# A change to a kernel

A Trainium2 kernel in Tile. Each change is traced through the code before it is run; then its result is given, and at the end why.

## The inputs

From the reference program:

~~~python
D_MODEL = 1024
BATCH = 1
SEQ = 512
DEPTH = 1
HEAD_DIM = 64
NSA_HEADS = 8
NSA_KV_HEADS = 2
SWA_HEADS = 8
SWA_KV_HEADS = 2
CMP_BLOCK = 32
CMP_STRIDE = 16
CMP_HIDDEN = 256
SLC_BLOCK = 64
N_SELECT = 16
NSA_WINDOW = 512
SWA_WINDOW = 128
Q_BLOCK = 128
RMS_EPS = 1e-6
NEG = -1e30
BIG = 1e30
NSA_WIDTH = NSA_HEADS * HEAD_DIM
SWA_WIDTH = SWA_HEADS * HEAD_DIM
KV_NSA = NSA_KV_HEADS * HEAD_DIM
KV_SWA = SWA_KV_HEADS * HEAD_DIM
SPLIT_SIZES = (NSA_WIDTH, 2 * KV_NSA, 2 * KV_NSA, 2 * KV_NSA, 3 * NSA_HEADS, NSA_WIDTH,
               SWA_WIDTH, 2 * KV_SWA, SWA_WIDTH, 2 * D_MODEL)
D_IN = sum(SPLIT_SIZES)
DEPTH_2 = 2
N_MIXERS = 2
N_A = (DEPTH_2 + 1) // 2
N_B = DEPTH_2 // 2
N_META = 16
EXPAND = 2
E_CONV = EXPAND * D_MODEL
CONV_WIDTH = 3
E_MLSTM = EXPAND * D_MODEL
N_HEADS = 4
DV = E_MLSTM // N_HEADS
DK = DV // 2
QK = N_HEADS * DK
CHUNK = 64
_drawn_inputs = setup_inputs
def setup_inputs(seed=0):
    out = dict(first_inputs(seed))
    for name, value in second_inputs(seed + 1).items():
        if name != "x":
            out[name + "_2"] = value
    return out
def setup_inputs(seed=0):
    import zlib
    import numpy as np
    out = dict(_drawn_inputs(seed))
    spreads = {}
    factors = {'b_ada': 2.928, 'pe_cmp_k': 45.209, 'pe_cmp_v': 8.0, 'mlstm_head_norm_w_2': 4.69}
    for name, (base, spread) in spreads.items():
        noise = np.random.default_rng([zlib.crc32(name.encode()), seed]).standard_normal(out[name].shape)
        drawn = base * np.exp(spread * noise) if base else spread * noise
        out[name] = __import__('jax').numpy.asarray(drawn.astype(out[name].dtype))
    for name, factor in factors.items():
        out[name] = (out[name] * factor).astype(out[name].dtype)
    return out
~~~

## The kernel

This version passes the check below. Parts that the changes do not touch are left out, as marked.

~~~python
from contextlib import ExitStack, contextmanager
import numpy as np
import concourse.bass as bass
import concourse.tile as tile
from concourse import mybir
from concourse._compat import with_exitstack
from concourse.masks import make_identity
F32 = mybir.dt.float32
F32R = mybir.dt.float32r
AF = mybir.ActivationFunctionType
OP = mybir.AluOpType
PSUM = bass.MemoryType.PSUM
S = 512
D = 1024
KT = 8
META = 16
T = S + META
EPS = 1e-6
BIG = 1e30
SLOPES = [2.0 ** -(h + 1) for h in range(8)]
NTYPE_COLS = 384
ORDER = (3, 2, 1, 0)
FILL = 1e6
HALF = T // 2
V_C, V_GPRE, V_GPOST, V_NW0, V_NW1, V_FIN = 0, 8, 16, 24, 32, 40
V_BADA = 48
V_CONV = 72
V_HN = 120
NV = 136
class View:
    __slots__ = ("tile", "steps", "arr", "_reach")
    def __init__(self, tile, steps, arr):
        self.tile, self.steps, self.arr, self._reach = tile, steps, arr, None
    def _with(self, step, arr):
        return View(self.tile, self.steps + (step,), arr)
    @property
    def shape(self):
        return self.arr.shape
    def __getitem__(self, idx):
        return self._with(lambda t: t[idx], self.arr[idx])
    def bitcast(self, dt):
        return self._with(lambda t: t.bitcast(dt), self.arr)
    def to_broadcast(self, shape):
        return self._with(lambda t: t.to_broadcast(shape), np.broadcast_to(self.arr, shape))
    def rearrange(self, pattern, **sizes):
        left, right = (s.split() for s in pattern.replace("(", " ( ").replace(")", " ) ").split("->"))
        def groups(words):
            out, cur = [], None
            for w in words:
                if w == "(":
                    cur = []
                elif w == ")":
                    out.append(cur)
                    cur = None
                elif cur is None:
                    out.append([w])
                else:
                    cur.append(w)
            return out
        lg, rg = groups(left), groups(right)
        full, names = [], []
        for g, n in zip(lg, self.arr.shape):
            known = 1
            for w in g:
                known *= sizes.get(w, 1)
            for w in g:
                full.append(n if len(g) == 1 else sizes.get(w, n // known))
                names.append(w)
        arr = self.arr.reshape(full) if len(full) != self.arr.ndim else self.arr
        order = [names.index(w) for g in rg for w in g]
        arr = arr.transpose(order)
        shape, at = [], 0
        for g in rg:
            n = 1
            for _ in g:
                n *= arr.shape[at]
                at += 1
            shape.append(n)
        new = arr.reshape(shape) if len(shape) != arr.ndim else arr
        assert new.size == 0 or np.shares_memory(new, self.tile.base), pattern
        return self._with(lambda t: t.rearrange(pattern, **sizes), new)
# ... lines 82 to 96 left out
    def real(self):
        t = self.tile.bind()
        for s in self.steps:
            t = s(t)
        return t
class Tile(View):
    __slots__ = ("pool", "dtype", "name", "slot", "before", "ops", "writers", "readers", "bound", "base", "dims")
    def __init__(self, pool, shape, dtype, name, slot, before):
        n = 1
        for d in shape[1:]:
            n *= d
        self.base = np.zeros((128, n), np.int8)
        View.__init__(self, self, (), self.base[:shape[0]].reshape(shape))
        self.pool, self.dims, self.dtype, self.name, self.slot, self.before = pool, shape, dtype, name, slot, before
        self.ops, self.writers, self.readers, self.bound = [], [], [], None
    def bind(self):
        if self.bound is None:
            self.bound = self.pool.real.tile(list(self.dims), self.dtype, name=self.slot, tag=self.slot)
        return self.bound
class Pool:
    def __init__(self, real):
        self.real, self.tags, self.count = real, {}, 0
    def tile(self, shape, dtype, name=None, tag=None, bufs=1):
        if tag is None:
            self.count += 1
            return Tile(self, list(shape), dtype, name, f"{name}_{self.count}", None)
        ring = self.tags.setdefault(tag, [0, [None] * bufs])
        k = ring[0] % bufs
        ring[0] += 1
        t = Tile(self, list(shape), dtype, name, f"{tag}_{k}", ring[1][k])
        ring[1][k] = t
        return t
# ... lines 129 to 131 left out
    def __init__(self, plan, name, real):
        self._plan, self._name, self._real = plan, name, real
    def __getattr__(self, method):
        def call(*args, **kw):
            self._plan.note(self._name, getattr(self._real, method), method, args, kw)
        return call
def _free(v):
    n = 1
    for d in v.shape[1:]:
        n *= d
    return n
class Plan:
    HOP = 0.2
    def __init__(self, nc):
        self.ops, self.free, self.dma_free, self.table = [], {}, 0.0, None
        self.prio = 0.0
        self.pe, self.dve = Engine(self, "PE", nc.tensor), Engine(self, "DVE", nc.vector)
        self.act, self.pool = Engine(self, "ACT", nc.scalar), Engine(self, "POOL", nc.gpsimd)
        self.sp = Engine(self, "SP", nc.sync)
        self.count = 0
# ... lines 152 to 199 left out
        def fn():
            call(*[v.real() if isinstance(v, View) else v for v in args],
                 **{k: v.real() if isinstance(v, View) else v for k, v in kw.items()})
        self.add(eng, fn, reads, writes, *self.cost(eng, method, out, args, kw, views))
    def add(self, eng, fn, reads, writes, dur, lat, table=None, nbytes=0):
# ... lines 205 to 210 left out
        def on(o):
            if o is not op:
                deps[id(o)] = o
# ... lines 214 to 249 left out
    def after(self, o, op):
        if o.eng == op.eng and not o.bytes:
            return o.end if op.eng == "PE" else o.end + o.lat
        return o.end + o.lat + self.HOP
    def flush(self):
# ... lines 255 to 259 left out
        def put(op):
            nonlocal n
            n += 1
            heapq.heappush(soon[op.eng], (op.ready, op.prio, n, op))
        for op in self.ops:
            if not op.wait:
                put(op)
        left = len(self.ops)
        while left:
# ... lines 269 to 297 left out
            for o in op.nexts:
                o.ready = max(o.ready, self.after(op, o))
                o.wait -= 1
                if not o.wait:
                    put(o)
            op.nexts = []
        self.ops = []
class Weights:
    def __init__(self, plan, pool, units, stages, parts):
        self.plan, self.pool, self.units = plan, pool, units
        self.stages, self.nparts = stages, parts
        self.loaded, self.done, self.used = 0, 0, 0
        self.stage, self.parts = {}, {}
        self.ahead = 2
    def load_to(self, n):
        while self.loaded < min(n, len(self.units)):
            ap, w = self.units[self.loaded]
            t = self.pool.tile([128, 1024], F32, name="wst", tag="wst", bufs=self.stages)
            self.plan.sp.dma_start(t[:, :w], ap)
            self.stage[self.loaded] = t
            self.loaded += 1
    def split_to(self, n, lo=None):
        n = min(n, len(self.units))
        while self.done < n:
# ... lines 322 to 325 left out
            hi = self.pool.tile([128, 1024], F32R, name="whi", tag="whi", bufs=self.nparts)
            lo_t = self.pool.tile([128, 1024], F32R, name="wlo", tag="wlo", bufs=self.nparts)
# ... lines 328 to 332 left out
    def get(self, ahead=None):
        i = self.used
        self.used += 1
        self.split_to(i + 1 + (self.ahead if ahead is None else ahead))
        return self.parts.pop(i)
class Banks:
    def __init__(self, pool):
        self.pool, self.at = pool, {}
    def __call__(self, shape=(128, 512), among=tuple(range(8))):
        n = self.at.get(among, 0)
        self.at[among] = n + 1
        b = among[n % len(among)]
        return self.pool.tile(list(shape), F32, name=f"bank{b}", tag=f"bank{b}")
def trunk(ctx, tc, a, out):
    nc = tc.nc
    plan = Plan(nc)
    V, A, G, PE, SP = plan.dve, plan.act, plan.pool, plan.pe, plan.sp
    def pool(stack, name, space=None):
        return Pool(stack.enter_context(tc.tile_pool(name=name, bufs=1, **({"space": space} if space else {}))))
    @contextmanager
    def phase():
        with ExitStack() as stack:
            yield stack
            plan.flush()
    units = []
    def add(name, n, w=1024):
        for i in (range(n) if isinstance(n, int) else n):
            units.append((a[name][i], w))
# ... lines 361 to 388 left out
    W = Weights(plan, wpool, units, 3, 3)
    def mm3(o, w, m, start, stop):
        PE.matmul(o, w[0], m[0], start=start, stop=False)
        PE.matmul(o, w[0], m[1], start=False, stop=False)
        PE.matmul(o, w[1], m[0], start=False, stop=stop)
    def kview(w, kt):
        return [t.rearrange("p (k c) -> p k c", k=kt) for t in w]
    def proj(ps, w, u, kt=KT, c=slice(0, 128)):
        for k in range(kt):
            mm3(ps, (w[0][:, k, c], w[1][:, k, c]), (u[0][:, k], u[1][:, k]), k == 0, k == kt - 1)
    x1 = const.tile([128, KT, T], F32, name="x1")
    vec = const.tile([128, NV], F32, name="vec")
# ... lines 401 to 403 left out
    ident = const.tile([128, 128], F32, name="ident")
    plan.add("POOL", lambda: make_identity(nc, ident.real()), [], [ident], 0.6, 0.1)
    ones = const.tile([128, 128], F32, name="ones")
    V.memset(ones, 1.0)
    epsc = const.tile([128, 1], F32, name="epsc")
    V.memset(epsc, EPS)
    warm = const.tile([128, 1], F32, name="warm")
    A.activation(warm, epsc, AF.Sqrt)
    Gc = const.tile([128, KT], F32, name="Gc")
    Sc = const.tile([128, KT], F32, name="Sc")
    Gg = const.tile([128, KT], F32, name="Gg")
    b1 = const.tile([128, KT], F32, name="b1")
    V.tensor_scalar(b1, vec[:, V_BADA + 8:V_BADA + 16], 1.0, 0.0, op0=OP.add, op1=OP.add)
    def stat_cols(ss, n0, n, r, among=tuple(range(8)), early=False):
        nt = (n + 127) // 128
        full = n // 128
        sums = ss if isinstance(ss, list) else [ss]
        pcs = [bank((128, 8), among) for _ in range(nt if early else 1)]
        steps = [(t, e) for e in range(len(sums)) for t in range(nt)] if early else \
            [(t, e) for t in range(nt) for e in range(len(sums))]
        for t, e in steps:
            w = min(128, n - 128 * t)
            PE.matmul(pcs[t % len(pcs)][:w, t:t + 1], sums[e][:, n0 + t * 128:n0 + t * 128 + w], ones[:, 0:1],
                      start=(e == 0), stop=(e == len(sums) - 1))
        if early:
            parts = [(min(128, n - 128 * t), slice(t, t + 1)) for t in range(nt)]
        else:
            parts = [(128, slice(0, full))] if full else []
            if nt > full:
                parts.append((n - 128 * full, slice(full, nt)))
        for w, c in parts:
            A.activation(r[:w, c], pcs[c.start % len(pcs)][:w, c], AF.Sqrt, bias=epsc[:w], scale=1.0 / D)
        for w, c in parts:
            V.reciprocal(r[:w, c], r[:w, c])
    def cols_bc(r, n, sb, outs, among=tuple(range(8))):
        nt = (n + 127) // 128
        pb = [bank(among=among), None]
        if n > 512:
            pb[1] = bank((128, 128), among)
        for t in range(nt):
            w = min(128, n - 128 * t)
            dg = sb.tile([128, 128], F32, name="dg", tag="dg", bufs=4)
            V.tensor_scalar(dg[:w, :w], ident[:w, :w], r[:w, t:t + 1], 0.0, op0=OP.mult, op1=OP.add)
            o = pb[0][:, t * 128:t * 128 + w] if t < 4 else pb[1][:, :w]
            PE.matmul(o, ones[:w], dg[:w, :w], start=True, stop=True)
        A.copy(outs[:, :min(n, 512)], pb[0][:, :min(n, 512)])
        if n > 512:
            A.copy(outs[:, 512:n], pb[1][:, :n - 512])
        return pb[0]
    upool = pool(ctx, "upool")
    uh = upool.tile([128, KT, T], F32R, name="uh")
    ul = upool.tile([128, KT, T], F32R, name="ul")
    hh, hl = uh[:, :, META:], ul[:, :, META:]
    def split_u(m, hs, vcol):
        A.activation(uh[:, m, hs], x1[:, m, hs], AF.Copy, scale=vec[:, vcol + m:vcol + m + 1])
        V.scalar_tensor_tensor(ul[:, m, hs], x1[:, m, hs], vec[:, vcol + m:vcol + m + 1], uh[:, m, hs].bitcast(F32),
                               op0=OP.mult, op1=OP.subtract)
    QS = upool.tile([128, 8, 2, S], F32R, name="qs")
    kvx = ExitStack()
    kvp = pool(kvx, "kvp")
    KH = {t: kvp.tile([128, 2, S], F32R, name="kh" + t) for t in "swb"}
    KL = {t: kvp.tile([128, S], F32R, name="kl" + t) for t in "swb"}
    vh = kvp.tile([128, 4, NTYPE_COLS], F32R, name="vh")
    vl = kvp.tile([128, 4, NTYPE_COLS], F32R, name="vl")
    gt = kvp.tile([128, 4, 24], F32, name="gt")
    KCH = kvp.tile([128, 2, 32], F32R, name="kch")
    KCL = kvp.tile([128, 2, 32], F32R, name="kcl")
    vch = kvp.tile([32, 128], F32R, name="vch")
    vcl = kvp.tile([32, 128], F32R, name="vcl")
    def evac_k(ps, kh, kl):
        for g in range(2):
            s = slice(64 * g, 64 * g + 64)
            o = slice(64 - 64 * g, 128 - 64 * g)
            A.copy(kh[s, g], ps[s])
            A.copy(kh[o, g], ps[s])
            V.tensor_tensor(kl[s], ps[s], kh[s, g].bitcast(F32), op=OP.subtract)
    def evac_q(ps, j):
        for g in range(2):
            s = slice(64 * g, 64 * g + 64)
            o = slice(64 - 64 * g, 128 - 64 * g)
            A.activation(QS[s, j, g], ps[s], AF.Copy, scale=-0.125)
            V.scalar_tensor_tensor(QS[o, j, g], ps[s], -0.125, QS[s, j, g].bitcast(F32), op0=OP.mult, op1=OP.subtract)
    def evac_raw(ps, t):
        V.memset(t[64:128, :, S - 16:], 0.0)
        for g in range(2):
            s = slice(64 * g, 64 * g + 64)
            A.copy(t[0:64, g], ps[s])
            V.tensor_copy(t[64:128, g, 0:S - 16], ps[s, 16:])
    cx = ExitStack()
    cp = pool(cx, "cp")
    Ak = [cp.tile([128, 2, S], F32, name=f"ak{i}") for i in range(2)]
    pe_t = cp.tile([128, 2, 16], F32, name="pe_t")
    w2t = cp.tile([128, 2, 2, 64], F32, name="w2t")
    SP.dma_start(pe_t, a["pe"])
    SP.dma_start(w2t, a["wc2"])
    with phase() as sx:
        sp = pool(sx, "sp")
        acc = [bank(among=(i,)) for i in range(6)]
        ss = sp.tile([128, S], F32, name="ss")
        rbc = sp.tile([128, S], F32, name="rbc")
        adas = {}
        def big(dt):
            return sp.tile([128, 2048], dt, name="ada", tag="ada", bufs=3)
        def ada_load(i, pieces=1):
            t = big(F32).rearrange("p (k c) -> p k c", k=KT)
            src = a["wada"][i].rearrange("p (k c) -> p k c", k=KT)
            n = KT // pieces
            for e in range(pieces):
                SP.dma_start(t[:, e * n:e * n + n], src[:, e * n:e * n + n])
            adas[i] = t
        def ada_mac(i, n=KT):
            t = adas.pop(i)
            m = [sp.tile([128, 256], F32, name=f"mac{e}", tag=f"mac{e}", bufs=2) for e in range(2)]
            for e in range(2):
                V.tensor_scalar(m[e], t[:, e], vec[:, V_C + e:V_C + e + 1], 0.0, op0=OP.mult, op1=OP.add)
            for k in range(2, n):
                V.scalar_tensor_tensor(m[k % 2], t[:, k], vec[:, V_C + k:V_C + k + 1], m[k % 2], op0=OP.mult, op1=OP.add)
            V.tensor_tensor(m[0], m[0], m[1], op=OP.add)
            return [(t[:, k], vec[:, V_C + k:V_C + k + 1]) for k in range(n, KT)] + [(m[0], ones[:, 0:1])]
        def modmm(k, m):
            pm = bank((128, 2), (6, 7))
            for j in range(2):
                for e, (t, c) in enumerate(m):
                    PE.matmul(pm[:, j:j + 1], t[:, j * 128:j * 128 + 128], c, start=(e == 0), stop=(e == len(m) - 1))
            V.tensor_scalar(Gc[:, k:k + 1], pm[:, 0:1], b1[:, k:k + 1], vec[:, V_GPRE + k:V_GPRE + k + 1],
                            op0=OP.add, op1=OP.mult)
            V.tensor_scalar(Sc[:, k:k + 1], pm[:, 1:2], vec[:, V_BADA + k:V_BADA + k + 1], 0.0,
                            op0=OP.add, op1=OP.add)
        def mkx(k, eng, r):
            eng.tensor_tensor(x1[:, k, META:], x1[:, k, META:], r, op=OP.mult)
        def mkh(k):
            t = sp.tile([128, S], F32, name="ht", tag="ht", bufs=3)
            A.activation(hh[:, k], x1[:, k, META:], AF.Identity, bias=Sc[:, k:k + 1], scale=Gc[:, k:k + 1])
            A.activation(t, x1[:, k, META:], AF.Identity, bias=Sc[:, k:k + 1], scale=Gc[:, k:k + 1])
            V.tensor_tensor(hl[:, k], t, hh[:, k].bitcast(F32), op=OP.subtract)
# ... lines 539 to 545 left out
        for k in range(KT):
            sq = ss if k == 0 else sp.tile([128, S], F32, name="sq", tag="ht", bufs=3)
# ... lines 548 to 550 left out
        rc0 = sp.tile([128, 4], F32, name="rc0")
# ... lines 552 to 583 left out
        pv = [bank((128, 408), (b,)) for b in (6, 7, 0, 1)]
        def blocks(dt):
            t = big(dt)
            return [t[:, i * 992:i * 992 + 992].rearrange("p (l c) -> p l c", l=16) for i in range(2)]
# ... lines 588 to 609 left out
        def mtile():
            ps = bank(among=among)
            proj(ps, kview(W.get(), KT), (hh, hl))
            return ps
        hid = [None, None]
        pc = [None, None]
        def cmp_half(i, half):
# ... lines 617 to 623 left out
            if half == 1:
                th = sp.tile([62, 256], F32, name=f"th{i}")
                hd = sp.tile([62, 256], F32, name=f"hd{i}")
# ... lines 627 to 635 left out
        V.tensor_scalar(gt, gt, 1.0, 0.25, op0=OP.add, op1=OP.mult)
# ... lines 637 to 641 left out
        kb = mtile()
# ... lines 643 to 649 left out
        w2d = sp.tile([128, 2, 128], F32, name="w2d")
# ... lines 651 to 653 left out
        for i in range(2):
# ... lines 655 to 657 left out
            ht = sp.tile([128, 2, 62], F32, name=f"hT{i}")
# ... lines 659 to 670 left out
        z64 = sp.tile([128, 64], F32, name="z64")
# ... lines 672 to 684 left out
    with phase() as sx:
        sp = pool(sx, "sp2")
        zt = sp.tile([128, 8, S], F32, name="zt")
        B = [sp.tile([128, S], F32, name=f"B{j}") for j in range(4)]
        identr = sp.tile([128, 128], F32R, name="identr")
        band = sp.tile([128, 128], F32R, name="band")
        base3 = sp.tile([128, 4, 32], F32, name="base3")
        nsink = sp.tile([128, 8], F32, name="nsink")
        rowok = sp.tile([128, 1], F32, name="rowok")
# ... lines 694 to 701 left out
        z128 = sp.tile([128, 128], F32, name="z128")
        V.memset(z128, 0.0)
        G.affine_select(out=z128, in_=z128, pattern=[[1, 128]], compare_op=OP.is_ge, fill=BIG, base=-1,
                        channel_multiplier=-1)
        V.tensor_copy(band, z128)
        G.iota(base3, pattern=[[128, 4], [-16, 32]], base=-31, channel_multiplier=1,
               allow_small_or_imprecise_dtypes=True)
        G.affine_select(out=base3, in_=base3, pattern=[[128, 4], [-16, 32]], compare_op=OP.is_ge, fill=BIG, base=-31,
                        channel_multiplier=1)
        V.memset(rowok, 1.0)
        G.affine_select(out=rowok, in_=rowok, pattern=[[0, 1]], compare_op=OP.is_ge, fill=0.0, base=-31,
                        channel_multiplier=1)
# ... lines 714 to 724 left out
        def per_chunk(i, t):
            n = 32 if t == "c" else (128 if i == 0 else 256) if t == "b" else 128 * (i + 1)
            return min(4, S // n), n
        def scores(i, g, t):
# ... lines 729 to 733 left out
            P = []
            for j in range(4):
                if j % per == 0:
                    ch = sp.tile([128, S], F32, name="P", tag="P", bufs=8)
# ... lines 738 to 740 left out
            nm = sp.tile([128, 4], F32, name="nm", tag="nm", bufs=6)
            sm = sp.tile([128, 4], F32, name="sm", tag="sm", bufs=6)
# ... lines 743 to 763 left out
            if t == "b":
                ns = nsink[:, 4 * g:4 * g + 4]
                V.tensor_tensor(nm, nm, ns, op=OP.min)
                es = sp.tile([128, 4], F32, name="es", tag="es", bufs=4)
# ... lines 768 to 784 left out
        def trans(P, off, n):
            tr = bank(among=(2, 3))
            for j in range(4):
                PE.transpose(tr[:n, j * 128:j * 128 + 128], P[j][:, off:off + n], ident)
            ph = sp.tile([128, S], F32R, name="ph", tag="ph", bufs=2)
            pl = sp.tile([128, S], F32R, name="pl", tag="pl", bufs=2)
            A.copy(ph[:n], tr[:n])
            V.tensor_tensor(pl[:n], tr[:n], ph[:n].bitcast(F32), op=OP.subtract)
            return ph, pl
# ... lines 794 to 801 left out
        def set_g(g):
            if g != at_g[0]:
                f = 1.0 / 16 if g else 16.0
                for j in range(4):
                    G.tensor_scalar(B[j], B[j], f, 0.0, op0=OP.mult, op1=OP.add)
                at_g[0] = g
        def pv_step(st, sc):
# ... lines 809 to 828 left out
            if last:
                p0 = 4 if t == "b" else 0
                qb = slice(i * 128, i * 128 + 128)
                if not both:
                    og[p0] = sp.tile([128, 4, 128], F32, name=f"og{p0}", tag=f"og{p0}")
# ... lines 834 to 846 left out
    nss = [npool.tile([128, T], F32, name=f"nss{e}") for e in range(2)]
    ss5 = npool.tile([128, T], F32, name="ss5")
    RS = [slice(0, HALF - META), slice(HALF - META, S)]
    HS = [slice(0, HALF), slice(HALF, T)]
    with phase() as sx:
        sp = pool(sx, "sp3")
        Th = sp.tile([128, KT, S], F32R, name="Th")
        Tl = sp.tile([128, KT, S], F32R, name="Tl")
        def gate_cols(i):
            t = sp.tile([128, KT, 256], F32, name="ada2", tag="ada2", bufs=1)
            SP.dma_start(t, a["wada"][8 + i].rearrange("p (k c) -> p k c", k=KT))
            m = [sp.tile([128, 256], F32, name=f"mg{e}", tag=f"mg{e}", bufs=2) for e in range(2)]
            for e in range(2):
                V.tensor_scalar(m[e], t[:, e], vec[:, V_C + e:V_C + e + 1], 0.0, op0=OP.mult, op1=OP.add)
            for k in range(2, KT):
                V.scalar_tensor_tensor(m[k % 2], t[:, k], vec[:, V_C + k:V_C + k + 1], m[k % 2], op0=OP.mult, op1=OP.add)
            return m
        def gate_mm(i, m):
            pm = bank((128, 2))
            for j in range(2):
                for e in range(2):
                    PE.matmul(pm[:, j:j + 1], m[e][:, j * 128:j * 128 + 128], ones[:, 0:1], start=(e == 0), stop=(e == 1))
            c = slice(2 * i, 2 * i + 2)
            V.tensor_tensor(Gg[:, c], pm, vec[:, V_BADA + 16 + 2 * i:V_BADA + 18 + 2 * i], op=OP.add)
            V.tensor_tensor(Gg[:, c], Gg[:, c], vec[:, V_GPOST + 2 * i:V_GPOST + 2 * i + 2], op=OP.mult)
        for p in range(4):
# ... lines 873 to 880 left out
            for e in range(2):
# ... lines 882 to 884 left out
                tb = sp.tile([128, S], F32, name="tb", tag="tb", bufs=2)
                ua = sp.tile([128, S], F32, name="ua", tag="ua", bufs=2)
# ... lines 887 to 893 left out
        for k in range(0, KT, 2):
            SP.dma_start(x1[:, k:k + 2, META:], a["xT"][k * 128:(k + 2) * 128].rearrange("(k p) t -> p k t", p=128))
        SP.dma_start(x1[:, :, :META], a["metaT"].rearrange("(k p) t -> p k t", p=128))
        y = sp.tile([128, KT, S], F32, name="y")
        def wout_half(hf, between):
            rs = RS[hf]
            n = rs.stop - rs.start
            ss = sp.tile([128, HALF], F32, name="ss3", tag="ss3", bufs=2)
            for m in range(KT):
                ps = bank((128, n))
                proj(ps, kview(W.get(), KT), (Th[:, :, rs], Tl[:, :, rs]))
                A.copy(y[:, m, rs], ps)
                sq = ss if m == 0 else sp.tile([128, HALF], F32, name="sq3", tag="sq3", bufs=2)
                A.activation(sq[:, :n], ps, AF.Square)
# ... lines 908 to 912 left out
        def x1_pieces(hf, ss):
# ... lines 914 to 916 left out
            def stat():
                d["r"] = sp.tile([128, 3], F32, name="r1", tag="r1", bufs=2)
                stat_cols(ss, 0, n, d["r"])
            def bc():
                d["rb"] = sp.tile([128, HALF], F32, name="rb3", tag="rb3", bufs=2)
                cols_bc(d["r"], n, sp, d["rb"])
            def up(m):
                V.scalar_tensor_tensor(y[:, m, rs], y[:, m, rs], Gg[:, m:m + 1], d["rb"][:, :n], op0=OP.mult, op1=OP.mult)
                xr = x1[:, m, META + rs.start:META + rs.stop]
                (G if m % 2 else V).tensor_tensor(xr, xr, y[:, m, rs], op=OP.add)
                A.activation(uh[:, m, hs], x1[:, m, hs], AF.Copy, scale=vec[:, V_NW0 + m:V_NW0 + m + 1])
            def low(m):
                V.scalar_tensor_tensor(ul[:, m, hs], x1[:, m, hs], vec[:, V_NW0 + m:V_NW0 + m + 1],
                                       uh[:, m, hs].bitcast(F32), op0=OP.mult, op1=OP.subtract)
            def square(m):
                eng, e = (G, 1) if m % 2 else (V, 0)
                sq = nss[e][:, hs] if m < 2 else sp.tile([128, HALF], F32, name="sq4", tag="sq4", bufs=4)
                A.activation(sq, x1[:, m, hs], AF.Square)
                if m >= 2:
                    eng.tensor_tensor(nss[e][:, hs], nss[e][:, hs], sq, op=OP.add)
            out = [stat, bc, lambda: up(0)]
            for m in range(1, KT):
                out += [lambda m=m: up(m), lambda m=m: low(m - 1), lambda m=m: square(m - 1)]
            return out + [lambda: low(KT - 1), lambda: square(KT - 1)]
        ss0 = wout_half(0, {})
        pieces = x1_pieces(0, ss0)
# ... lines 943 to 946 left out
    with phase() as sx:
        sp = pool(sx, "sp4")
        rb = sp.tile([128, T], F32, name="rb4")
        rb2 = sp.tile([128, T], F32, name="rb42")
        cw = sp.tile([128, 48], F32, name="cw")
        V.tensor_scalar(cw, vec[:, V_CONV:V_CONV + 48], 0.5, 0.0, op0=OP.mult, op1=OP.add)
        def rms_half_bc(hf):
            hs = HS[hf]
            r = sp.tile([128, 3], F32, name="r4", tag="r4", bufs=2)
            stat_cols(nss, hs.start, HALF, r, (6, 7))
            cols_bc(r, HALF, sp, rb[:, hs], (6, 7))
            V.tensor_tensor(rb2[:, hs], rb[:, hs], rb[:, hs], op=OP.mult)
        def bank2():
            return [bank((128, HALF)) for _ in range(2)]
        def proj2(w):
            ps = bank2()
            for e in range(2):
                proj(ps[e], w, (uh[:, :, HS[e]], ul[:, :, HS[e]]))
            return ps
        gbuf = {}
        def conv_out(c, last=False):
            gh, gl = gbuf.pop(c)
            for p in range(4):
                w = kview(W.get(), 4)
                for e in range(2):
# ... lines 972 to 974 left out
                    for s in range(2):
                        proj(ps[s], w, (gh[:, :, HS[s]], gl[:, :, HS[s]]), 4, cs)
                        V.tensor_tensor(x1[:, m, HS[s]], x1[:, m, HS[s]], ps[s], op=OP.add)
                    if last:
                        split_u(m, slice(0, T), V_NW1)
                        if m == 0:
                            A.activation(ss5, x1[:, m], AF.Square)
                        else:
                            sq = sp.tile([128, T], F32, name="sq5", tag="tz", bufs=2)
                            A.activation(sq, x1[:, m], AF.Square)
                            G.tensor_tensor(ss5, ss5, sq, op=OP.add)
        def ev_c(pc):
            cs = sp.tile([128, T], F32, name="cs", tag="cs", bufs=2)
            for e in range(2):
                V.tensor_tensor(cs[:, HS[e]], pc[e], rb2[:, HS[e]], op=OP.mult)
            return cs
        def ev_x(f, cs, px):
            cxt = sp.tile([128, T + 2], F32, name="cx", tag="cx", bufs=2)
            yv = sp.tile([128, T], F32, name="yv", tag="yv", bufs=2)
            V.memset(cxt[:, 0:2], 0.0)
            for e in range(2):
                V.tensor_tensor(cxt[:, 2 + HALF * e:2 + HALF * e + HALF], cs[:, HS[e]], px[e], op=OP.mult)
            V.tensor_scalar(yv, cxt[:, 0:T], cw[:, 3 * f:3 * f + 1], 0.0, op0=OP.mult, op1=OP.add)
            for j in (1, 2):
                V.scalar_tensor_tensor(yv, cxt[:, j:j + T], cw[:, 3 * f + j:3 * f + j + 1], yv, op0=OP.mult, op1=OP.add)
            G.tensor_tensor(yv, yv, rb, op=OP.mult)
            return yv
        def ev_z(yv, pz):
            zr = sp.tile([128, T], F32, name="zr", tag="zr", bufs=2)
            tz = sp.tile([128, T], F32, name="tz", tag="tz", bufs=2)
            for e in range(2):
                V.tensor_tensor(zr[:, HS[e]], pz[e], rb[:, HS[e]], op=OP.mult)
            A.activation(tz, zr, AF.Tanh, scale=0.5)
            V.scalar_tensor_tensor(zr, tz, 1.0, zr, op0=OP.add, op1=OP.mult)
            G.tensor_tensor(yv, yv, zr, op=OP.mult)
        def ev_b(f, yv, pb):
            gh, gl = gbuf[f // 4]
            gv = sp.tile([128, T], F32, name="gv", tag="gv", bufs=2)
            for e in range(2):
                V.tensor_tensor(gv[:, HS[e]], yv[:, HS[e]], pb[e], op=OP.mult)
            A.copy(gh[:, f % 4], gv)
            V.tensor_tensor(gl[:, f % 4], gv, gh[:, f % 4].bitcast(F32), op=OP.subtract)
        for f in range(16):
            if f % 4 == 0:
                gbuf[f // 4] = (sp.tile([128, 4, T], F32R, name="gh", tag="gh", bufs=2),
                                sp.tile([128, 4, T], F32R, name="gl", tag="gl", bufs=2))
            if f == 0:
                ws = [kview(W.get(2 - q), KT) for q in range(3)]
                pss = [bank2() for _ in range(3)]
                for e in range(2):
                    for q in range(3):
                        proj(pss[q][e], ws[q], (uh[:, :, HS[e]], ul[:, :, HS[e]]))
                    rms_half_bc(e)
                yv = ev_x(f, ev_c(pss[0]), pss[1])
# ... lines 1029 to 1033 left out
            ev_b(f, yv, proj2(kview(W.get(), KT)))
            if f % 4 == 0 and f:
                conv_out(f // 4 - 1)
        conv_out(3, True)
    UR = (uh[:, :, META:], ul[:, :, META:])
    TT = [(0, 128), (128, 128), (256, 128), (384, 128), (512, META)]
    with phase() as sx:
        gp = pool(sx, "gp5")
        maskn = gp.tile([128, 128], F32, name="maskn")
        V.memset(maskn, 0.0)
        G.affine_select(out=maskn, in_=maskn, pattern=[[1, 128]], compare_op=OP.is_ge, fill=-BIG, base=0,
                        channel_multiplier=-1)
        sel = gp.tile([4, 4, 128], F32, name="sel")
        V.memset(sel, -1.0)
        G.affine_select(out=sel, in_=sel, pattern=[[1, 4], [0, 128]], compare_op=OP.is_equal, fill=0.0, base=0,
                        channel_multiplier=-1)
        gb = gp.tile([64, 1], F32, name="gb")
        SP.dma_start(gb, a["gb"])
        hn = gp.tile([128, 16], F32, name="hn")
        V.tensor_scalar(hn, vec[:, V_HN:V_HN + 16], 0.25, 0.0, op0=OP.mult, op1=OP.add)
        acol = gp.tile([128, 5, 4], F32, name="acol")
        emc = gp.tile([128, 4, 4], F32, name="emc")
        Mn = gp.tile([4, T], F32, name="Mn")
        r5 = gp.tile([128, 5], F32, name="r5")
        rq = gp.tile([128, 4], F32, name="rq")
        rb = gp.tile([128, T], F32, name="rb5")
        ssf = [t[:, :S] for t in nss]
        QF = QS.rearrange("p a b t -> p (a b t)")
        sp = pool(sx, "sp5")
        H = {}
        def head_tiles(h):
            H[h] = d = {"PT": []}
            for nm, c, n in (("qh", 0, 2), ("ql", 2, 2), ("vh", 4, 5), ("vl", 9, 5)):
                d[nm] = QF[:, c * S:(c + n) * S].rearrange("p (c t) -> p c t", c=n)
            for nm, shape, dt in (("kh", [128, 2, T], F32R), ("kl", [128, 2, T], F32R), ("nM", [128, S], F32), ("den", [128, S], F32), ("so", [128, 4, S], F32),
                                  ("num", [128, 4, S], F32), ("ssq", [128, S], F32), ("rb", [128, S], F32),
                                  ("Gh", [128, 4, S], F32R), ("Gl", [128, 4, S], F32R)):
                d[nm] = sp.tile(shape, dt, name=nm, tag=nm)
        head_tiles(0)
        t1, t2 = (H[0][n].rearrange("p c t -> p (c t)") for n in ("num", "so"))
        gx, ge, gw = (t1[:4, i * T:i * T + T] for i in range(3))
        gl_, zer = (t2[:4, i * T:i * T + T] for i in range(2))
        g64 = t2[:64, 2 * T:3 * T]
        V.memset(zer, 0.0)
        w = kview([t[:, :512] for t in W.get()], KT)
        pg = [bank((64, HALF)) for _ in range(2)]
        for k in range(KT):
            for e in range(2):
                mm3(pg[e], (w[0][:, k], w[1][:, k]), (uh[:, k, HS[e]], ul[:, k, HS[e]]), k == 0, k == KT - 1)
        def gates():
            stat_cols(ss5, 0, T, r5)
            stat_cols(ss5, META, S, rq)
            cols_bc(r5, T, sp, rb)
            for e in range(2):
                V.tensor_tensor(g64[:, HS[e]], pg[e], rb[:64, HS[e]], op=OP.mult)
            A.activation(g64, g64, AF.Identity, bias=gb)
            A.copy(gx, g64[32:36])
            V.scalar_tensor_tensor(ge, gx, -1.0, gx, op0=OP.mult, op1=OP.min)
            A.activation(ge, ge, AF.Exp)
            V.tensor_scalar(gw, ge, 1.0, 0.0, op0=OP.add, op1=OP.add)
            A.activation(gl_, gw, AF.Ln)
            V.scalar_tensor_tensor(gw, gw, -1.0, ge, op0=OP.add, op1=OP.subtract)
            V.tensor_tensor(gl_, gl_, gw, op=OP.subtract)
            V.scalar_tensor_tensor(gx, gx, 0.0, gl_, op0=OP.min, op1=OP.subtract)
            V.tensor_tensor_scan(ge, gx, zer, 0.0, op0=OP.add, op1=OP.add)
            V.tensor_tensor(gw, g64[0:4], ge, op=OP.subtract)
            V.tensor_tensor_scan(Mn, gw, gw, 0.0, op0=OP.max, op1=OP.max)
            V.tensor_tensor(ge, ge, Mn, op=OP.add)
        def gates_cols():
            pt = bank((128, 9, 4))
            for t, (t0, n) in enumerate(TT):
                PE.transpose(pt[:n, t], gw[:, t0:t0 + n], ident[:4, :4])
            for t in range(4):
                PE.transpose(pt[:, 5 + t], ge[:, META + t * 128:META + t * 128 + 128], ident[:4, :4])
            V.tensor_copy(acol[:, :4], pt[:, :4])
            V.tensor_copy(acol[:META, 4], pt[:META, 4])
            A.activation(emc, pt[:, 5:9], AF.Exp, scale=-1.0)
        def q_tile(h, c):
            d = H[h]
            ps = bank()
            proj(ps, kview(W.get(), KT), UR)
            A.activation(d["qh"][:, c], ps, AF.Copy, scale=1.0 / 16)
            V.scalar_tensor_tensor(d["ql"][:, c], ps, 1.0 / 16, d["qh"][:, c].bitcast(F32), op0=OP.mult, op1=OP.subtract)
        def k_tile(h, c):
            d = H[h]
            w = kview(W.get(), KT)
            for e in range(2):
                ps = bank((128, HALF))
                proj(ps, w, (uh[:, :, HS[e]], ul[:, :, HS[e]]))
                A.copy(d["kh"][:, c, HS[e]], ps)
                V.tensor_tensor(d["kl"][:, c, HS[e]], ps, d["kh"][:, c, HS[e]].bitcast(F32), op=OP.subtract)
        def v_tiles(h):
            d = H[h]
            pv = [bank() for _ in range(5)]
            for q in range(4):
                w = kview(W.get(), 2)
                for t, (t0, n) in enumerate(TT):
                    for kk in range(2):
                        k = 2 * q + kk
                        mm3(pv[t][:n], (uh[:, k, t0:t0 + n], ul[:, k, t0:t0 + n]), (w[0][:, kk], w[1][:, kk]),
                            k == 0, k == KT - 1)
            for t, (t0, n) in enumerate(TT):
                A.activation(d["vh"][:n, t], pv[t][:n], AF.Copy, scale=r5[:n, t:t + 1])
                V.scalar_tensor_tensor(d["vl"][:n, t], pv[t][:n], r5[:n, t:t + 1], d["vh"][:n, t].bitcast(F32),
                                       op0=OP.mult, op1=OP.subtract)
        def nm_bc(h):
            ps = bank()
            PE.matmul(ps, sel[:, h], Mn[:, META:], start=True, stop=True)
            A.copy(H[h]["nM"], ps)
        def s_tile(h, t):
            d = H[h]
            t0, n = TT[t]
            r0 = max(t0 - META, 0)
            N = S - r0
            ps = bank()
            for c in range(2):
                mm3(ps[:n, :N], (d["kh"][:, c, t0:t0 + n], d["kl"][:, c, t0:t0 + n]),
                    (d["qh"][:, c, r0:], d["ql"][:, c, r0:]), c == 0, c == 1)
            m0 = META if t == 0 else 0
            nd = n - m0
            nM = d["nM"]
            Dm = sp.tile([128, S], F32, name="Dm", tag="Dm", bufs=2)
            G.tensor_tensor(Dm[:n, :nd], nM[:n, r0:r0 + nd], maskn[:n, m0:m0 + nd], op=OP.add)
            A.activation(Dm[:n, :nd], Dm[:n, :nd], AF.Exp, bias=acol[:n, t, h:h + 1])
            if N > nd:
                A.activation(Dm[:n, nd:N], nM[:n, r0 + nd:], AF.Exp, bias=acol[:n, t, h:h + 1])
            V.scalar_tensor_tensor(Dm[:n, :N], Dm[:n, :N], r5[:n, t:t + 1], ps[:n, :N], op0=OP.mult, op1=OP.mult)
            ph = sp.tile([128, N], F32R, name=f"pth{t}", tag=f"pth{t}")
            pl = sp.tile([128, N], F32R, name=f"ptl{t}", tag=f"ptl{t}")
            A.copy(ph[:n], Dm[:n, :N])
            V.tensor_tensor(pl[:n], Dm[:n, :N], ph[:n].bitcast(F32), op=OP.subtract)
            den = d["den"]
            if t == 0:
                G.tensor_copy(den, Dm)
            else:
                G.tensor_tensor(den[:n, r0:], den[:n, r0:], Dm[:n, :N], op=OP.add)
            d["PT"].append((ph, pl, r0, n))
        def z_tile(h, c):
            d = H[h]
            ps = bank()
            proj(ps, kview(W.get(), KT), UR)
            zr = sp.tile([128, S], F32, name="zr", tag="zr", bufs=2)
            V.tensor_tensor(zr, ps, rb[:, META:], op=OP.mult)
            A.activation(d["so"][:, c], zr, AF.Tanh, scale=0.5)
            V.scalar_tensor_tensor(d["so"][:, c], d["so"][:, c], 1.0, zr, op0=OP.add, op1=OP.mult)
        def o_tile(h, c):
            d = H[h]
            ps = bank()
            proj(ps, kview(W.get(), KT), UR)
            zr = sp.tile([128, S], F32, name="zr", tag="zr", bufs=2)
            V.tensor_tensor(zr, ps, rb[:, META:], op=OP.mult)
            A.activation(zr, zr, AF.Tanh, scale=0.5)
            V.scalar_tensor_tensor(d["so"][:, c], zr, 1.0, d["so"][:, c], op0=OP.add, op1=OP.mult)
        def num_tile(h, c):
            d = H[h]
            ps = bank()
            cs = slice(c * 128, c * 128 + 128)
            for t, (ph, pl, r0, n) in enumerate(d["PT"]):
                mm3(ps[:, r0:], (d["vh"][:n, t, cs], d["vl"][:n, t, cs]), (ph[:n], pl[:n]), t == 0, t == 4)
            A.copy(d["num"][:, c], ps)
            if c == 0:
                A.activation(d["ssq"], ps, AF.Square)
            else:
                sq = sp.tile([128, S], F32, name="sq5", tag="sq5", bufs=2)
                A.activation(sq, ps, AF.Square)
                G.tensor_tensor(d["ssq"], d["ssq"], sq, op=OP.add)
        def r_cols(h):
            d = H[h]
            pcol = bank((128, 8))
            for t in range(4):
                ts = slice(t * 128, t * 128 + 128)
                PE.matmul(pcol[:, t:t + 1], d["den"][:, ts], ones[:, 0:1], start=True, stop=True)
                PE.matmul(pcol[:, 4 + t:5 + t], d["ssq"][:, ts], ones[:, 0:1], start=True, stop=True)
            dc = sp.tile([128, 8], F32, name="dc", tag="dc", bufs=2)
            rc = sp.tile([128, 4], F32, name="rc", tag="rc", bufs=2)
            V.tensor_tensor(dc[:, :4], pcol[:, :4], rq, op=OP.mult)
            V.tensor_tensor(dc[:, 4:8], pcol[:, 4:8], rq, op=OP.mult)
            V.tensor_tensor(dc[:, 4:8], dc[:, 4:8], rq, op=OP.mult)
            V.scalar_tensor_tensor(rc, dc[:, :4], -1.0, dc[:, :4], op0=OP.mult, op1=OP.max)
            V.tensor_tensor(rc, rc, emc[:, :, h], op=OP.max)
            V.scalar_tensor_tensor(rc, rc, EPS, rc, op0=OP.mult, op1=OP.mult)
            V.scalar_tensor_tensor(rc, dc[:, 4:8], 1.0 / 512, rc, op0=OP.mult, op1=OP.add)
# ... lines 1216 to 1219 left out
        def r_bc(h):
            d = H[h]
            cols_bc(d["rc"], S, sp, d["rb"])
        def g_scale(h, c):
            n = H[h]["num"][:, c]
            V.scalar_tensor_tensor(n, n, hn[:, 4 * h + c:4 * h + c + 1], H[h]["rb"], op0=OP.mult, op1=OP.mult)
        def g_gate(h, c, eng):
            d = H[h]
            n = d["num"][:, c]
            eng.tensor_tensor(n, n, d["so"][:, c], op=OP.mult)
            A.copy(d["Gh"][:, c], n)
        def g_low(h, c):
            d = H[h]
            V.tensor_tensor(d["Gl"][:, c], d["num"][:, c], d["Gh"][:, c].bitcast(F32), op=OP.subtract)
        def out_evac(m, ps, rs, last):
            xr = x1[:, m, META + rs.start:META + rs.stop]
            V.tensor_tensor(xr, xr, ps, op=OP.add)
            if last:
                e = m % 2
                sq = ssf[e][:, rs] if m < 2 else sp.tile([128, S], F32, name="sqf", tag="sq5", bufs=2)[:, :256]
                A.activation(sq, xr, AF.Square)
                if m >= 6:
                    ends.append(sq)
                elif m >= 2:
                    (G if e else V).tensor_tensor(ssf[e][:, rs], ssf[e][:, rs], sq, op=OP.add)
                if m in (3, 5):
                    A.activation(xr, xr, AF.Copy, scale=vec[:, V_FIN + m:V_FIN + m + 1])
        def out_pair(h, p, rs=slice(0, S), last=False):
            d = H[h]
            w = kview(W.get(), 4)
            n = rs.stop - rs.start
            for e in range(2):
                ps = bank((128, n))
                proj(ps, w, (d["Gh"][:, :, rs], d["Gl"][:, :, rs]), 4, slice(e * 128, e * 128 + 128))
                out_evac(2 * p + e, ps, rs, last)
        def out_first():
# ... lines 1256 to 1265 left out
            for m in range(4):
                out_evac(m, pss[m], rs, True)
        ends = []
        def final(hf):
            rs = slice(256 * hf, 256 * hf + 256)
            r = sp.tile([128, 2], F32, name="rf", tag="rf", bufs=2)
            rf = sp.tile([128, S], F32, name="rfb", tag="Dm", bufs=2)[:, :256]
            stat_cols([t[:, rs] for t in ssf] + ends, 0, 256, r, early=True)
            ends.clear()
            prf = cols_bc(r, 256, sp, rf)
            for k in range(0, KT, 2):
                o = H[3]["so" if hf else "num"][:, k // 2].rearrange("p (e t) -> p e t", e=2)
                for m in (k, k + 1):
                    xr = x1[:, m, META + rs.start:META + rs.stop]
                    if m in (3, 5):
                        G.tensor_tensor(o[:, m - k], xr, rf, op=OP.mult)
                    else:
                        V.scalar_tensor_tensor(o[:, m - k], xr, vec[:, V_FIN + m:V_FIN + m + 1], prf[:, :256],
                                               op0=OP.mult, op1=OP.mult)
                SP.dma_start(out[k * 128:(k + 2) * 128, rs].rearrange("(k p) t -> p k t", p=128), o)
        for h in range(4):
# ... lines 1287 to 1333 left out
        for p in range(2, 4):
            out_pair(3, p, slice(0, 256), True)
        for p in range(4):
            out_pair(3, p, slice(256, 512), True)
            if p == 0:
                final(0)
        final(1)
@with_exitstack
def tile_kernel(ctx: ExitStack, tc: tile.TileContext, a, out):
    ctx.enter_context(tc.manual_schedule())
    trunk(ctx, tc, a, out)
def _cols(w, cols=128):
    K, N = w.shape
    return np.ascontiguousarray(
        w.reshape(K // 128, 128, N // cols, cols).transpose(2, 1, 0, 3)).reshape(N // cols, 128, -1)
def _rows(w, kt):
    K, N = w.shape
    return np.ascontiguousarray(w.reshape(K // (128 * kt), kt, 128, N).transpose(0, 2, 1, 3)).reshape(-1, 128, kt * N)
def _col(v):
    return np.ascontiguousarray(np.asarray(v).reshape(-1, 128).T)
def layout(inp):
# ... lines 1355 to 1358 left out
    r["metaT"] = np.ascontiguousarray(g["meta_tokens_2"].T)
    r["vec"] = np.ascontiguousarray(np.concatenate([
        _col(g["c"][0]), _col(g["g_pre"][0]), _col(g["g_post"][0]), _col(g["norm_w_2"][0]), _col(g["norm_w_2"][1]),
        _col(g["final_norm_w_2"]), _col(g["b_ada"][0]),
# ... lines 1363 to 1389 left out
    def c(nm, s, e):
        return w[:, off[nm] + s:off[nm] + e]
    def pair(nm, j):
        return np.concatenate([c(nm, 64 * j, 64 * j + 64), c(nm, 256 + 64 * j, 320 + 64 * j)], axis=1)
# ... lines 1394 to 1424 left out
def kernel(**inputs):
    import concourse.bacc as _bacc
    from concourse.bass_utils import run_bass_kernel_spmd as _run
    nc = _bacc.Bacc("TRN2", target_bir_lowering=False, num_devices=1)
    arrays, aps = {}, {}
    for name, v in layout(inputs).items():
        arrays["in_" + name] = v
        aps[name] = nc.dram_tensor("in_" + name, v.shape, mybir.dt.from_np(v.dtype), kind="ExternalInput").ap()
    out = nc.dram_tensor("out_0", (D, S), F32, kind="ExternalOutput").ap()
# ... lines 1434 to 1438 left out
~~~

## The check

Each version is built for the chip and then run in the instruction-level simulator with its race detector on. The run must end, and the outputs must be finite and agree with the reference within bounds. A version can fail by a data race, a semaphore race, a deadlock, NaN or inf, wrong values, a read of memory that it has not written, or a refusal by the build. The simulator fills memory that was never written with NaN and refuses most reads of bytes that still belong to an earlier tile. Tile gives a tile its slot at its first write; tiles of one tag take their slots in the order in which the code first writes them, while other ready work may be reordered; a deadlock over slots is found when the kernel is built.

## Change 1, to the kernel above

~~~diff
--- before.py
+++ after.py
@@ -1043,17 +1043,17 @@
         V.memset(maskn, 0.0)
         G.affine_select(out=maskn, in_=maskn, pattern=[[1, 128]], compare_op=OP.is_ge, fill=-BIG, base=0,
                         channel_multiplier=-1)
-        sel = gp.tile([4, 4, 128], F32, name="sel")
-        V.memset(sel, -1.0)
-        G.affine_select(out=sel, in_=sel, pattern=[[1, 4], [0, 128]], compare_op=OP.is_equal, fill=0.0, base=0,
-                        channel_multiplier=-1)
+        um = gp.tile([128, KT, 48], F32R, name="um")
+        V.tensor_scalar(um[:, :, 16:32], x1[:, :, S:], 0.0, 0.0, op0=OP.mult, op1=OP.add)
+        V.tensor_copy(um[:, :, 0:16], uh[:, :, S:].bitcast(F32))
+        V.tensor_copy(um[:, :, 32:48], ul[:, :, S:].bitcast(F32))
         gb = gp.tile([64, 1], F32, name="gb")
         SP.dma_start(gb, a["gb"])
         hn = gp.tile([128, 16], F32, name="hn")
         V.tensor_scalar(hn, vec[:, V_HN:V_HN + 16], 0.25, 0.0, op0=OP.mult, op1=OP.add)
         acol = gp.tile([128, 5, 4], F32, name="acol")
         emc = gp.tile([128, 4, 4], F32, name="emc")
-        Mn = gp.tile([4, T], F32, name="Mn")
+        Mp = gp.tile([36, S], F32R, name="Mp")
         r5 = gp.tile([128, 5], F32, name="r5")
         rq = gp.tile([128, 4], F32, name="rq")
         rb = gp.tile([128, T], F32, name="rb5")
@@ -1070,11 +1070,19 @@
                                   ("Gh", [128, 4, S], F32R), ("Gl", [128, 4, S], F32R)):
                 d[nm] = sp.tile(shape, dt, name=nm, tag=nm)
         head_tiles(0)
+        sel0 = H[0]["ssq"][:36].rearrange("p (h q) -> p h q", h=4)
+        V.memset(sel0, 0.0)
+        for b in (0, -32):
+            G.affine_select(out=sel0, in_=sel0, pattern=[[1, 4], [0, 128]], compare_op=OP.not_equal, fill=-1.0, base=-b,
+                            channel_multiplier=-1)
+        sel = gp.tile([36, 4, 128], F32R, name="sel")
+        V.tensor_copy(sel, sel0)
         t1, t2 = (H[0][n].rearrange("p c t -> p (c t)") for n in ("num", "so"))
         gx, ge, gw = (t1[:4, i * T:i * T + T] for i in range(3))
-        gl_, zer = (t2[:4, i * T:i * T + T] for i in range(2))
+        gl_ = t2[:4, :T]
+        zer, zer36 = t2[:4, T:2 * T], t2[:36, T:T + S]
         g64 = t2[:64, 2 * T:3 * T]
-        V.memset(zer, 0.0)
+        V.memset(t2[:36, T:2 * T], 0.0)
         w = kview([t[:, :512] for t in W.get()], KT)
         pg = [bank((64, HALF)) for _ in range(2)]
         for k in range(KT):
@@ -1097,8 +1105,11 @@
             V.scalar_tensor_tensor(gx, gx, 0.0, gl_, op0=OP.min, op1=OP.subtract)
             V.tensor_tensor_scan(ge, gx, zer, 0.0, op0=OP.add, op1=OP.add)
             V.tensor_tensor(gw, g64[0:4], ge, op=OP.subtract)
-            V.tensor_tensor_scan(Mn, gw, gw, 0.0, op0=OP.max, op1=OP.max)
-            V.tensor_tensor(ge, ge, Mn, op=OP.add)
+            V.tensor_tensor_scan(gl_, gw, gw, 0.0, op0=OP.max, op1=OP.max)
+            V.tensor_copy(Mp, zer36)
+            A.copy(Mp[:4], gl_[:, META:])
+            V.tensor_tensor(Mp[32:36], gl_[:, META:], Mp[:4].bitcast(F32), op=OP.subtract)
+            V.tensor_tensor(ge, ge, gl_, op=OP.add)
         def gates_cols():
             pt = bank((128, 9, 4))
             for t, (t0, n) in enumerate(TT):
@@ -1127,18 +1138,28 @@
             pv = [bank() for _ in range(5)]
             for q in range(4):
                 w = kview(W.get(), 2)
-                for t, (t0, n) in enumerate(TT):
+                for kk in range(2):
+                    k = 2 * q + kk
+                    for e in ((1, 0) if k else (0, 1)):
+                        n = 16 if e else 48
+                        PE.matmul(pv[4][:n], um[:, k, :n], w[e][:, kk], start=(k == 0 and not e),
+                                  stop=(k == KT - 1 and not e))
+                for t, (t0, n) in enumerate(TT[:4]):
                     for kk in range(2):
                         k = 2 * q + kk
                         mm3(pv[t][:n], (uh[:, k, t0:t0 + n], ul[:, k, t0:t0 + n]), (w[0][:, kk], w[1][:, kk]),
                             k == 0, k == KT - 1)
+            low = sp.tile([128, S], F32, name="vm", tag="zr", bufs=2)[:META]
+            A.copy(low, pv[4][32:48])
+            V.tensor_tensor(low, low, pv[4][:META], op=OP.add)
             for t, (t0, n) in enumerate(TT):
-                A.activation(d["vh"][:n, t], pv[t][:n], AF.Copy, scale=r5[:n, t:t + 1])
-                V.scalar_tensor_tensor(d["vl"][:n, t], pv[t][:n], r5[:n, t:t + 1], d["vh"][:n, t].bitcast(F32),
+                v = pv[t][:n] if t < 4 else low
+                A.activation(d["vh"][:n, t], v, AF.Copy, scale=r5[:n, t:t + 1])
+                V.scalar_tensor_tensor(d["vl"][:n, t], v, r5[:n, t:t + 1], d["vh"][:n, t].bitcast(F32),
                                        op0=OP.mult, op1=OP.subtract)
         def nm_bc(h):
             ps = bank()
-            PE.matmul(ps, sel[:, h], Mn[:, META:], start=True, stop=True)
+            PE.matmul(ps, sel[:, h], Mp, start=True, stop=True)
             A.copy(H[h]["nM"], ps)
         def s_tile(h, t):
             d = H[h]
@@ -1272,7 +1293,7 @@
             rf = sp.tile([128, S], F32, name="rfb", tag="Dm", bufs=2)[:, :256]
             stat_cols([t[:, rs] for t in ssf] + ends, 0, 256, r, early=True)
             ends.clear()
-            prf = cols_bc(r, 256, sp, rf)
+            cols_bc(r, 256, sp, rf)
             for k in range(0, KT, 2):
                 o = H[3]["so" if hf else "num"][:, k // 2].rearrange("p (e t) -> p e t", e=2)
                 for m in (k, k + 1):
@@ -1280,7 +1301,7 @@
                     if m in (3, 5):
                         G.tensor_tensor(o[:, m - k], xr, rf, op=OP.mult)
                     else:
-                        V.scalar_tensor_tensor(o[:, m - k], xr, vec[:, V_FIN + m:V_FIN + m + 1], prf[:, :256],
+                        V.scalar_tensor_tensor(o[:, m - k], xr, vec[:, V_FIN + m:V_FIN + m + 1], rf,
                                                op0=OP.mult, op1=OP.mult)
                 SP.dma_start(out[k * 128:(k + 2) * 128, rs].rearrange("(k p) t -> p k t", p=128), o)
         for h in range(4):
~~~

### Trace

**Step 1. Hunks in order.**
- Setup: `sel` [4,4,128] F32 leaves; `um` [128,8,48] F32R enters `gp`, built from `x1`, `uh` and `ul` columns 512..527. `Mn` [4,528] becomes `Mp` [36,512] F32R.
- After `head_tiles(0)`: `sel0` is built in `H[0]["ssq"]` and copied to `sel` [36,4,128] F32R. The zero area of `t2` grows to 36 rows.
- `gates`: the max scan writes `gl_`; `Mp` gets zeros, a high part (rows 0..3) and a low part (rows 32..35).
- `v_tiles`: `pv[4]` is filled from `um` with 48 or 16 rows; `low` takes a slot of tag `zr`.
- `nm_bc`: the matmul contracts over 36 rows.
- `final`: `rf` in SBUF replaces the PSUM view `prf`.

**Step 2. `um` bytes.** Is every column written before the matmul? Columns 0..15 come from `uh[:, :, S:]`, 16..31 from `x1[:, :, S:]` times 0.0 plus 0.0, and 32..47 from `ul[:, :, S:]`. T is 528, so each source is [128,8,16]. `uh`, `ul` and `x1` were completed in the previous phase by `split_u` and the conv additions. `x1` is finite, so the middle is zero. All three writes produce F32R through arithmetic or copy instructions. Later `out_evac` writes to `x1` come after this read in program order, on overlapping views.

**Step 3. `pv[4]` accumulation.** Trip k=0: e=0, n=48, `start` true; rows 0..15 get uh·whi, rows 16..31 zero, rows 32..47 ul·whi. Then e=1, n=16, no start: uh·wlo adds into rows 0..15. Trip k=3: e=1 on 16 rows, then e=0 on 48. Trip k=7: e=1, then e=0 with `stop` true. Could the 16-row write leave a bad bit state? The PSUM page of the Trainium skill says bits are cleared over bank × quadrants written, then set per quadrant × column. The start covered quadrants 0 and 1 over all 512 columns, so every later write adds. The same three products as the old `mm3` are present: uh·whi, uh·wlo, ul·whi.

**Step 4. `low`.** `A.copy(low, pv[4][32:48])` reads rows starting at partition 32 into partitions 0..15. `V.tensor_tensor(low, low, pv[4][:META])` takes one PSUM input and one SBUF input, which is legal. The V read follows the A write through `low`, so the two engines do not touch the bank together. The result is [16,512], matching `d["vh"][:16, 4]`, with scale `r5[:16, 4:5]`, which `stat_cols` writes in its 16-row part.

**Step 5. Ring `zr`.** Can this extra tile block? `z_tile` and `o_tile` allocate and finish their tile inside one call, and `v_tiles` does the same. Shape [128,S] F32 agrees. No call holds two while wanting a third, so the ring of two has no cycle.

**Step 6. `sel0`.** The view is [36,4,128] over the 512 columns of `ssq`. For b=0 the expression is h − p; equality at p=h gives −1. For b=−32 the base is 32, so 32 − p + h is zero at p=32+h, rows 32..35. All else keeps 0. `not_equal` keeps the input where the comparison holds, so the fill falls on the right elements. The first `num_tile` overwrites all of `ssq` with `A.activation(d["ssq"], ps, AF.Square)` later in program order, after the copy into `sel` has read it.

**Step 7. `t2` regions.** `gl_` is columns 0..527, the zeros are 528..1055 on 36 rows, and `g64` is 1056..1583 on 64 rows; the width is 2048. `zer36` is 528..1039, inside the memset. Could `z_tile` overwrite `so` before the copy? It needs `rb`, which `gates` creates, so a valid program has it later.

**Step 8. `gates`.** Is `gl_` free when the scan overwrites it? Its last reader is `V.scalar_tensor_tensor(gx, gx, 0.0, gl_, ...)`, earlier. The scan writes the running maximum there, and `ge` adds it as before. `Mp` is zeroed in full, then rows 0..3 take the rounded maximum, then rows 32..35 take the residue. The subtract's two SBUF inputs both start in quadrant 0; the output starts at partition 32. The VectorE page of the Trainium skill ties its hang to inputs in different quadrants, which these are not.

**Step 9. `nm_bc`.** Output is −(hi+lo) for head h. Rows 4..31 hold zero in both operands, both written. Both operands are F32R. The residue keeps the precision of the split used elsewhere, so the exponent in `s_tile` moves by only a small rounding amount. No printed reader of `Mn` remains; the loop over heads is left out in part.

**Step 10. `final`.** `cols_bc` copies 256 columns into `rf` before any V use. The operands are now `xr` and `rf`, both in SBUF from partition 0. `rf` lives in a `Dm` slot; two calls use two slots, and no later tile needs them.

**Step 11. Space.** Bytes per partition, small tiles rounded to 32: const 18656 (printed), `upool` 66560, weights 36864, `npool` 6336, `gp` 512+1536+2048+32+64+96+64+2048+32+32+2112 = 8576. `sp5`: head tiles 49408, `Dm` 4096, `pth`/`ptl` 10752, `zr` 4096, `sq5` 4096, `dg` 2048, small 192, giving 74688. The sum is 211680 against 208 KiB = 212992, leaving 1312. The old total was 1472 lower. A hidden tile in `out_first`, `r_cols` or the const setup could matter and cannot be seen. Putting `sel0` in `ssq` avoids 2048 more bytes, which would not have fitted.

**Step 12. Weighing.** No printed line yields a fault. The riskiest new access is the mixed 48/16-row accumulation in `pv[4]`, opened by `start=(k == 0 and not e)` on 48 rows. Next is the narrow SBUF margin, which fits on printed tiles. The omitted lines leave a small risk of a build refusal. The forecast is that the version passes.

Verdict before the run: it passes the check (chance of passing: 85 in 100).

### Result

The version passed the check.

## Why change 1 passed

A near version was refused by the build:

~~~text
ValueError: Not enough space for pool "sp5" with 72.9375 kb per partition, max_allocated=0 in MemoryType.SB. There was 70 kb per partition left
  Pool allocated at kernel.py:351
  line 1455, in kernel: tile_kernel(tc, aps, out)
~~~

From that version to this one (the hunks that bear on the fault; one other is left out):

~~~diff
--- before.py
+++ after.py
@@ -1044,15 +1044,8 @@
         G.affine_select(out=maskn, in_=maskn, pattern=[[1, 128]], compare_op=OP.is_ge, fill=-BIG, base=0,
                         channel_multiplier=-1)
-        sel0 = gp.tile([36, 4, 128], F32, name="sel0")
-        V.memset(sel0, 0.0)
-        for b in (0, -32):
-            G.affine_select(out=sel0, in_=sel0, pattern=[[1, 4], [0, 128]], compare_op=OP.not_equal, fill=-1.0, base=-b,
-                            channel_multiplier=-1)
-        sel = gp.tile([36, 4, 128], F32R, name="sel")
-        V.tensor_copy(sel, sel0)
         um = gp.tile([128, KT, 48], F32R, name="um")
-        V.tensor_scalar(um[:, :, 16:32], x1[:, :, :META], 0.0, 0.0, op0=OP.mult, op1=OP.add)
-        V.tensor_copy(um[:, :, 0:16], uh[:, :, :META].bitcast(F32))
-        V.tensor_copy(um[:, :, 32:48], ul[:, :, :META].bitcast(F32))
+        V.tensor_scalar(um[:, :, 16:32], x1[:, :, S:], 0.0, 0.0, op0=OP.mult, op1=OP.add)
+        V.tensor_copy(um[:, :, 0:16], uh[:, :, S:].bitcast(F32))
+        V.tensor_copy(um[:, :, 32:48], ul[:, :, S:].bitcast(F32))
         gb = gp.tile([64, 1], F32, name="gb")
         SP.dma_start(gb, a["gb"])
@@ -1061,5 +1054,4 @@
         acol = gp.tile([128, 5, 4], F32, name="acol")
         emc = gp.tile([128, 4, 4], F32, name="emc")
-        Mn = gp.tile([4, T], F32, name="Mn")
         Mp = gp.tile([36, S], F32R, name="Mp")
         r5 = gp.tile([128, 5], F32, name="r5")
@@ -1079,4 +1071,11 @@
                 d[nm] = sp.tile(shape, dt, name=nm, tag=nm)
         head_tiles(0)
+        sel0 = H[0]["ssq"][:36].rearrange("p (h q) -> p h q", h=4)
+        V.memset(sel0, 0.0)
+        for b in (0, -32):
+            G.affine_select(out=sel0, in_=sel0, pattern=[[1, 4], [0, 128]], compare_op=OP.not_equal, fill=-1.0, base=-b,
+                            channel_multiplier=-1)
+        sel = gp.tile([36, 4, 128], F32R, name="sel")
+        V.tensor_copy(sel, sel0)
         t1, t2 = (H[0][n].rearrange("p c t -> p (c t)") for n in ("num", "so"))
         gx, ge, gw = (t1[:4, i * T:i * T + T] for i in range(3))
@@ -1107,9 +1106,9 @@
             V.tensor_tensor_scan(ge, gx, zer, 0.0, op0=OP.add, op1=OP.add)
             V.tensor_tensor(gw, g64[0:4], ge, op=OP.subtract)
-            V.tensor_tensor_scan(Mn, gw, gw, 0.0, op0=OP.max, op1=OP.max)
+            V.tensor_tensor_scan(gl_, gw, gw, 0.0, op0=OP.max, op1=OP.max)
             V.tensor_copy(Mp, zer36)
-            A.copy(Mp[:4], Mn[:, META:])
-            V.tensor_tensor(Mp[32:36], Mn[:, META:], Mp[:4].bitcast(F32), op=OP.subtract)
-            V.tensor_tensor(ge, ge, Mn, op=OP.add)
+            A.copy(Mp[:4], gl_[:, META:])
+            V.tensor_tensor(Mp[32:36], gl_[:, META:], Mp[:4].bitcast(F32), op=OP.subtract)
+            V.tensor_tensor(ge, ge, gl_, op=OP.add)
         def gates_cols():
             pt = bank((128, 9, 4))
~~~

The place most likely to break is SBUF space. The SBUF page of the Trainium skill gives about 208 KiB usable per partition. The message gives the near version's figures: `sp5` needs 72.9375 kb (74688 bytes) and 70 kb is left, so it was 2.9375 kb (3008 bytes) short.

Two `gp` tiles differ. `sel0 = gp.tile([36, 4, 128], F32, name="sel0")` cost 2048 bytes, and `Mn = gp.tile([4, T], F32, name="Mn")` cost 2112. This version builds `sel0` inside `H[0]["ssq"]`, which `head_tiles(0)` has already allocated, and scans the maximum into `gl_`. That frees 4160 bytes. If 70 kb is exact, 75840 bytes are left, 1152 above the need. Either tile alone, if kept, would exceed that spare.

The reuse is sound by order. `V.tensor_copy(sel, sel0)` reads `ssq` before `num_tile` writes it, and the last reader of the old `gl_` precedes the scan. The deciding rule, pool size against space left, comes from the message.

The near version's `um` also took `:META`, whereas `TT[4]` is `(512, META)`. What that would have produced is not run, because the build stopped first.

On a chip. No chip run of this version is shown, and a pass in the simulator leaves that open.

The trace in hindsight. The forecast was right. Step 11 decided it: its 74688 bytes for `sp5` equal the message's 72.9375 kb exactly, and it saw that a separate `sel0` of 2048 bytes would not fit. Its "leaving 1312" is false if 70 kb is exact: the spare is 1152, so 160 bytes lie outside its printed sum. The other numbers recount correctly, including 8576 for `gp` and 1472 of growth. The result settles its doubt about a hidden tile. The pass also shows that no left-out line reads `Mn`, which step 9 left open. Step 7 holds: `rb` is written inside `gates`, which is recorded as one call, so a valid `z_tile` is recorded after the copy into `Mp`.

To carry over. When a change adds small tiles beside a nearly full pool, add up every pool in bytes, and for each scratch tile moved into an existing one check that its last read precedes the host's next write.
